# A change to a kernel

A Trainium2 kernel in raw Bass. Each change is traced through the code before it is run; then its result is given, and at the end why.

## The inputs

From the reference program:

~~~python
D_MODEL = 1024
BATCH = 1
SEQ = 256
DEPTH = 2
CHUNK = 64
N_MIXERS = 2
N_CONV_LAYERS = (DEPTH + 1) // 2
N_MLA_LAYERS = DEPTH // 2
CONV_WIDTH = 31
MLA_HEADS = 8
MLA_NOPE = 128
MLA_ROPE = 64
MLA_V = 128
MLA_Q_RANK = 384
MLA_KV_RANK = 256
ROPE_THETA = 10000.0
Q_BLOCK = 128
PEER_HEADS = 8
PEER_N_KEYS = 128
PEER_N_EXPERTS = PEER_N_KEYS * PEER_N_KEYS
PEER_D_QUERY = 256
PEER_TOPK = 16
PEER_TOKEN_BLOCK = 128
LN_EPS = 1e-5
RMS_EPS = 1e-6
DEEPNORM_ALPHA = (2 * DEPTH) ** 0.25
DEEPNORM_BETA = (8 * DEPTH) ** -0.25
kernel_name = 'hybrid_conv_mla_peer_deepnorm'
_drawn_inputs = setup_inputs
def setup_inputs(seed: int = 0) -> dict:
    key = jax.random.key(seed)
    ks = jax.random.split(key, 32)
    f32 = jnp.float32
    D, L, Lc, Lm = D_MODEL, DEPTH, N_CONV_LAYERS, N_MLA_LAYERS
    nrm = lambda k, shape, s: jax.random.normal(k, shape, f32) * s
    gain = lambda k, shape: 1.0 + 0.02 * jax.random.normal(k, shape, f32)
    x = jax.random.normal(ks[0], (BATCH, SEQ, D), f32)
    offsets = jax.random.randint(ks[1], (BATCH, 1), 0, 4096, dtype=jnp.int32)
    positions = offsets + jnp.arange(SEQ, dtype=jnp.int32)[None, :]
    return {
        'x': x,
        'positions': positions,
        'conv_w_in': nrm(ks[2], (Lc, D, 2 * D), D ** -0.5),
        'conv_b_in': nrm(ks[3], (Lc, 2 * D), 0.02),
        'conv_w_dw': nrm(ks[4], (Lc, CONV_WIDTH, D), CONV_WIDTH ** -0.5),
        'conv_b_dw': nrm(ks[5], (Lc, D), 0.02),
        'conv_ln_g': gain(ks[6], (Lc, D)),
        'conv_ln_b': nrm(ks[7], (Lc, D), 0.02),
        'conv_w_out': nrm(ks[8], (Lc, D, D), D ** -0.5 * DEEPNORM_BETA),
        'conv_b_out': nrm(ks[9], (Lc, D), 0.02),
        'mla_w_in': nrm(ks[10], (Lm, D, MLA_Q_RANK + MLA_KV_RANK + MLA_ROPE), D ** -0.5),
        'mla_q_norm': gain(ks[11], (Lm, MLA_Q_RANK)),
        'mla_kv_norm': gain(ks[12], (Lm, MLA_KV_RANK)),
        'mla_w_uq': nrm(ks[13], (Lm, MLA_Q_RANK, MLA_HEADS * (MLA_NOPE + MLA_ROPE)), MLA_Q_RANK ** -0.5),
        'mla_w_uk': nrm(ks[14], (Lm, MLA_KV_RANK, MLA_HEADS * MLA_NOPE), MLA_KV_RANK ** -0.5),
        'mla_w_uv': nrm(ks[15], (Lm, MLA_KV_RANK, MLA_HEADS * MLA_V), MLA_KV_RANK ** -0.5 * DEEPNORM_BETA),
        'mla_w_out': nrm(ks[16], (Lm, MLA_HEADS * MLA_V, D), (MLA_HEADS * MLA_V) ** -0.5 * DEEPNORM_BETA),
        'peer_w_q': nrm(ks[17], (L, D, PEER_HEADS * PEER_D_QUERY), D ** -0.5),
        'peer_sub_keys': nrm(ks[18], (L, 2, PEER_N_KEYS, PEER_D_QUERY // 2), (PEER_D_QUERY // 2) ** -0.5),
        'peer_u': nrm(ks[19], (L, PEER_N_EXPERTS, D), D ** -0.5),
        'peer_v': nrm(ks[20], (L, PEER_N_EXPERTS, D), DEEPNORM_BETA),
        'ln1_g': gain(ks[21], (L, D)),
        'ln1_b': nrm(ks[22], (L, D), 0.02),
        'ln2_g': gain(ks[23], (L, D)),
        'ln2_b': nrm(ks[24], (L, D), 0.02),
    }
def setup_inputs(seed=0):
    import zlib
    import numpy as np
    out = dict(_drawn_inputs(seed))
    spreads = {}
    factors = {'mla_q_norm': 8.0, 'mla_kv_norm': 8.0}
    for name, (base, spread) in spreads.items():
        noise = np.random.default_rng([zlib.crc32(name.encode()), seed]).standard_normal(out[name].shape)
        drawn = base * np.exp(spread * noise) if base else spread * noise
        out[name] = __import__('jax').numpy.asarray(drawn.astype(out[name].dtype))
    for name, factor in factors.items():
        out[name] = (out[name] * factor).astype(out[name].dtype)
    return out
~~~

## The kernel

This version passes the check below. Parts that the changes do not touch are left out, as marked.

~~~python
from contextlib import ExitStack
import concourse.bass as bass
from concourse import mybir
F32 = mybir.dt.float32
F32R = mybir.dt.float32r
F16 = mybir.dt.float16
I32 = mybir.dt.int32
U32 = mybir.dt.uint32
ACT = mybir.ActivationFunctionType
ALU = mybir.AluOpType
AX = mybir.AxisListType
P = 128
D = 1024
T = 256
HALVES = T // P
KD = D // P
DEPTH = 2
ALPHA = float((2 * DEPTH) ** 0.25)
LN_EPS = 1e-5
RMS_EPS = 1e-6
# ... lines 21 to 29 left out
NOPE, ROPE = 128, 64
Q_RANK, KV_RANK = 384, 256
KQ, KKV = Q_RANK // P, KV_RANK // P
# ... lines 33 to 35 left out
PH = 8
NKEYS = 128
TOPK = 16
HP = 2 * PH
LOWEST = -3.0e38
RING = 3
# ... lines 42 to 45 left out
TALL, WIDE = 4, 4
CANDS = TALL * TOPK + (TOPK - TALL) * WIDE
BATCH = 8
BATCHES = T // BATCH
PER_BATCH = 2
# ... lines 51 to 58 stand in the diff
    FIRST[_name], BLOCKS[_name] = _g, _n
    _g += _n
PROJECTED = {"conv_in": 0, "wq0": 2 * KD, "u0": 2 * KD + HP, "mla_in": 2 * KD + HP + NKEYS}
PROJECTED["wq1"] = PROJECTED["mla_in"] + BLOCKS["mla_in"]
PROJECTED["u1"] = PROJECTED["wq1"] + HP
PARTS = 2
PART = KD // PARTS
SPLITS_BEFORE = [PARTS + KD + HALVES * PARTS * _n for _n in range(2 * DEPTH - 1)]
C_BIN, C_BDW, C_LNG, C_LNB, C_TAPS = 0, 2 * KD, 3 * KD, 4 * KD, 5 * KD
CONV_COLS = 5 * KD + KD * TAPS
M_FREQ = KQ + KKV
MLA_COLS = KQ + KKV + 1
# ... lines 71 to 75 left out
def program(nc, x_rows, x_cols, positions, conv_par, mla_par, ln_par, keys, w_uq, w_uk, w_uv,
            blocks, out):
    with ExitStack() as ctx:
        def sb(name, shape, dtype=F32):
            return ctx.enter_context(nc.sbuf_tensor(name, shape, dtype))
        def sem(name):
            return ctx.enter_context(nc.semaphore(name))
# ... lines 83 to 92 left out
        ones = sb("ones", [P, P])
# ... lines 94 to 98 left out
        work = ctx.enter_context(nc.psum_tensor("work", [P, 4, 512], F32))
        y = ctx.enter_context(nc.psum_tensor("y", [P, 4, 512], F32))
        def room(slot, width, dtype=None):
            flat = big[:].rearrange("p b t -> p (b t)")[:, slot * T:slot * T + width]
            return flat if dtype is None else flat.bitcast(dtype)
# ... lines 104 to 123 left out
        rest = [room(92, NKEYS), room(95, NKEYS)]
# ... lines 125 to 130 left out
        match = room(96, 16 * T, F16).rearrange("p (s k i) -> p s k i", s=2, i=TOPK)
        picked = room(112, 16 * T, F16).rearrange("p (s k i) -> p s k i", s=2, i=TOPK)
        by8 = room(96, 8 * T, F16).rearrange("p (s k i) -> p s k i", s=2, i=8)
        by4 = room(104, 4 * T, F16).rearrange("p (s k i) -> p s k i", s=2, i=4)
        by2 = room(108, 2 * T, F16).rearrange("p (s k i) -> p s k i", s=2, i=2)
# ... lines 136 to 142 stand in the diff
        spare = room(17, T)
# ... lines 144 to 155 stand in the diff
        probsT = room(69, 2 * 3 * P).rearrange("p (s n) -> p s n", s=2)
        att_st = room(72, 64)
# ... lines 158 to 164 stand in the diff
        block_used = sem("block_used")
        emptied = sem("emptied")
        xT_in_ok = [sem(f"xT_input_in_{part}") for part in range(PARTS)]
        conv_par_in = sem("conv_parameters_in")
        keys_in = sem("keys_in")
# ... lines 170 to 174 left out
        consts = sem("constants_made")
# ... lines 176 to 214 left out
        lat_sq_ok = sem("latent_squares")
        rms_mm = sem("rms_sums")
        rms_var = sem("rms_variance")
        rms_std = sem("rms_std")
# ... lines 219 to 224 left out
        value_ok = [sem(f"values_copied_{half}") for half in range(HALVES)]
        q_turn_ok = sem("queries_turned")
# ... lines 227 to 233 left out
        att_h = sem("attention_out_high")
        att_l = sem("attention_out_low")
# ... lines 236 to 245 left out
        end_of = {name: FIRST[name] + BLOCKS[name] for name in FIRST}
        block = ctx.enter_context(nc.Block())
        @block.sync
        def _(sp):
            def load(name, c):
                slot = c % RING
                src = blocks[name[:-1] if name[-1] in "01" else name]
                if name[-1] in "01":
                    src = src[int(name[-1])]
                sp.dma_start(raw[:, slot, :], src[c - FIRST[name]]).then_inc(landed[slot], 16)
            for part in range(PARTS):
                ks = slice(PART * part, PART * (part + 1))
                sp.dma_start(xT_in[:, ks, :], x_cols[:, ks, :]).then_inc(xT_in_ok[part], 16)
# ... lines 259 to 268 left out
            for h in range(HALVES):
                sp.wait_ge(x_ready[h], 2 * DEPTH * (1, PARTS)[h])
                sp.dma_start(out[h], x[:, h, :]).then_inc(out_ok, 16)
            sp.wait_ge(out_ok, 16 * HALVES)
        def make_low(eng, ops, c):
            slot = c % RING
            eng.wait_ge(high_made, c + 1)
            ops.tensor_tensor(low[:, slot, :], raw[:, slot, :], high[:, slot, :].bitcast(F32),
                              ALU.subtract).then_inc(low_made[slot], 1)
        @block.gpsimd
        def _(pool):
# ... lines 280 to 282 left out
            nc.gpsimd.iota(iota[:], [[1, P]], base=0, channel_multiplier=0,
                           allow_small_or_imprecise_dtypes=True).then_inc(consts, 1)
            nc.gpsimd.memset(ident[:], 0.0).then_inc(pool_fill, 1)
            nc.gpsimd.memset(ones[:], 1.0).then_inc(consts, 1)
            nc.gpsimd.memset(padded[:, :, 0:PAD], 0.0).then_inc(consts, 1)
            pool.wait_ge(pool_fill, 1)
            nc.gpsimd.affine_select(out=ident[:], in_=ident[:], compare_op=ALU.not_equal, fill=1.0,
                                    base=0, pattern=[[-1, P]], channel_multiplier=1).then_inc(consts, 1)
            low_stage(0, FIRST["conv_out"] + RING)
            for w in range(2, TAPS):
# ... lines 293 to 296 left out
                nc.gpsimd.tensor_tensor(total, products[:, w - 2, :] if w < 4 else total, product,
                                        ALU.add).then_inc(pool_step, 1)
            pool.wait_ge(pool_step, TAPS - 2)
            nc.gpsimd.tensor_tensor(conv[:, POOL_CHUNK, :], pool_sums[:, 0, :], pool_sums[:, 1, :],
                                    ALU.add).then_inc(pool_conv, 1)
            for layer in range(DEPTH):
                low_stage(FIRST[f"wq{layer}"], FIRST[f"wq{layer}"] + RING)
                u0 = FIRST[f"u{layer}"]
                low_stage(u0 + RING, u0 + PICK_LOWS[0])
                low_stage(u0 + PICK_LOWS[1], u0 + EARLY + 4)
# ... lines 307 to 313 stand in the diff
                    low_stage(FIRST["mla_out"], end_of["mla_out"])
        @block.tensor
        def _(pe):
            def wait_low(c):
                pe.wait_ge(low_made[c % RING], c // RING + 1)
            def project_block(name, c, splits=None, release=False):
                first = FIRST[name]
                wait_low(c)
                s = bank = c % RING
                if name[0] == "u":
                    bank = bank_of(c - first)
                    if c >= first + BANKS:
                        pe.wait_ge(emptied, c - BANKS + 1 - first + PROJECTED[name])
                elif c >= first + RING:
                    pe.wait_ge(emptied, c - RING + 1 - first + PROJECTED[name])
                for k in range(KD):
                    if splits is not None and k % PART == 0:
                        wait_xT(splits + k // PART)
                    cols = slice(k * P, (k + 1) * P)
                    for n, (w, m) in enumerate(((high, xT_high), (high, xT_low), (low, xT_high))):
                        mm = nc.tensor.matmul(work[:, bank, 0:T], w[:, s, cols], m[:, k, :],
                                              start=(k == 0 and n == 0),
                                              stop=(k == KD - 1 and n == 2))
                    if release and k == RING - 1:
                        mm.then_inc(xT_free, 1)
                mm.then_inc(block_used, 1)
            def project(name, blocks=None, splits=None, skip=0):
                first = FIRST[name]
                lo, hi = first + skip, first + (blocks or BLOCKS[name])
                head = max(lo, min(hi, first + RING))
                for g in range(lo, head):
                    project_block(name, g, splits if g == first else None)
                for g in range(head, hi):
                    project_block(name, g)
            def combine_block(a_slot, s, start, stop, halves=range(HALVES)):
                for h in halves:
                    rows = slice(h * P, (h + 1) * P)
                    for n, (a, v) in enumerate(((xT_high, high), (xT_high, low), (xT_low, high))):
                        for m in range(2):
                            mm = nc.tensor.matmul(y[:, 2 * h + m, :], a[:, a_slot, rows],
                                                  v[:, s, m * 512:(m + 1) * 512],
                                                  start=(start and n == 0), stop=(stop and n == 2))
                if HALVES - 1 in halves:
                    mm.then_inc(block_used, 1)
# ... lines 358 to 367 stand in the diff
                last = end_of[name] - RING
                def wait_block(g):
                    wait_low(g)
                    wait_chunk(g - FIRST[name])
                for g in range(FIRST[name], last):
                    wait_block(g)
                    combine_block(g - FIRST[name], g % RING, g == FIRST[name], False)
                combine_last(range(KD - RING, KD), last, wait_block)
            def column_sums(bank, col, src, chunks):
                for n, k in enumerate(chunks):
                    mm = nc.tensor.matmul(work[:, bank, col:col + T], ones[:], src[:, k, :],
                                          start=(n == 0), stop=(n == len(chunks) - 1))
                return mm
            def turn_x(n):
                for h in range(HALVES):
                    for k in range(KD):
                        if h == 0 and k == 0:
                            pe.wait_ge(x_ready[0], n + 1)
                        elif h == 1 and k % PART == 0:
                            pe.wait_ge(x_ready[1], PARTS * n + k // PART + 1)
                        mm = nc.tensor.transpose(work[:, 2 * h + k // 4, (k % 4) * P:(k % 4 + 1) * P],
                                                 x[:, h, k * P:(k + 1) * P], ident[:])
                        if k % PART == PART - 1:
                            mm.then_inc(x_turned, 1)
# ... lines 392 to 395 left out
            pe.wait_ge(consts, 4)
# ... lines 397 to 399 left out
            for c, k in enumerate(PE_CHUNKS):
                pe.wait_ge(glu_ok, k + 1)
                for w in range(TAPS):
                    pe.wait_ge(diag_ok, c * TAPS + w + 1)
                    mm = nc.tensor.matmul(y[:, c, 0:T], diagonals[:, c, w, :], padded[:, k, w:w + T],
                                          start=(w == 0), stop=(w == TAPS - 1))
                mm.then_inc(pe_conv, 1)
            by_vector = [k for chunks in DVE_CHUNKS for k in chunks]
            order = by_vector[:2] + list(PE_CHUNKS) + by_vector[2:] + [POOL_CHUNK]
            for n, k in enumerate(order):
# ... lines 410 to 415 left out
                mm = chunk_sum(0, conv, k, n)
            mm.then_inc(stat_mm, 1)
            for k in range(KD):
                pe.wait_ge(sq_ok, k + 1)
                mm = chunk_sum(T, squares, k, k)
            mm.then_inc(stat_mm, 1)
# ... lines 422 to 433 stand in the diff
                        if j >= 4:
                            pe.wait_ge(small_ok, j - 3)
                        elif j < 3:
                            pe.wait_ge(emptied, PROJECTED["wq1"])
                        if j == 12:
                            pe.wait_ge(lat_ok, 2)
                            pe.wait_ge(w_ukv_in, 16 * 3)
                        w, chunks, k0 = (uq_w[:, j], KQ, 0) if j < 12 else (uk_w[:, j - 12], KKV, KQ)
                        for k in range(chunks):
                            mm = nc.tensor.matmul(work[:, j % 4, 0:T], w[:, k, :], latent_n[:, k0 + k, :],
                                                  start=(k == 0), stop=(k == chunks - 1))
                        mm.then_inc(small_mm, 1)
                    def att_scores(h):
                        if h >= 2:
                            pe.wait_ge(att_m, h - 1)
                        for q in range(HALVES):
                            n = (q + 1) * P
                            cols = slice(q * P, q * P + n)
# ... lines 452 to 462 stand in the diff
                        if h >= 1:
                            pe.wait_ge(att_c, h)
                        for q in range(3):
                            mm = nc.tensor.transpose(work[:, 2, q * P:(q + 1) * P],
                                                     probs[:, h % 2, q * P:(q + 1) * P], ident[:])
                        mm.then_inc(att_t, 1)
                    def att_mix(h):
# ... lines 470 to 473 left out
                        if h >= 1:
                            pe.wait_ge(att_l, h)
                        for q, key, start, stop in ((0, 0, True, True), (1, 0, True, False), (1, 1, False, True)):
                            mm = nc.tensor.matmul(work[:, 3, q * P:(q + 1) * P],
# ... lines 478 to 480 left out
                        mm.then_inc(att_o, 1)
                    pe.wait_ge(small_ok, 12 + HEADS)
                    pe.wait_ge(q_turn_ok, 1)
                    att_scores(0)
                    att_scores(1)
                    for h in range(HALVES):
                        for m in range(2):
                            for k in range(KKV):
                                mm = nc.tensor.matmul(y[:, 2 * h + m, :],
                                                      latent_n[:, KQ + k, h * P:(h + 1) * P],
# ... lines 491 to 512 stand in the diff
                project(f"u{layer}", 1)
                pe.wait_ge(emptied, PROJECTED[f"u{layer}"])
                pe.wait_ge(keys_in, 16 * (layer + 1))
                for h in range(HALVES):
                    for j in range(HP):
                        if j % 4 == 0 and h == 1:
                            pe.wait_ge(score_ok, 8 * layer + j // 4 + 1)
                        mm = nc.tensor.matmul(y[:, j // 4, (j % 4) * P:(j % 4 + 1) * P],
                                              queryT[:, j, h * P:(h + 1) * P], keysT[:, j % 2, :],
                                              start=True, stop=True)
                        if j % 4 == 3:
                            mm.then_inc(score_mm, 1)
                project(f"u{layer}", EARLY, skip=1)
                pe.wait_ge(chosen_ok, layer + 1)
                for q in range(3):
                    for h in range(HALVES):
                        n = 2 * q + h
                        mm = nc.tensor.transpose(y[:, n // 4, (n % 4) * P:(n % 4 + 1) * P],
                                                 chosen[:, q, h * P:(h + 1) * P], ident[:])
                mm.then_inc(chosen_mm, 1)
                def spread(b):
# ... lines 534 to 539 left out
                    for t in range(BATCH):
                        cols = slice(t % 4 * NKEYS, (t % 4 + 1) * NKEYS)
                        for part in range(2):
                            token = slice(t * NKEYS, (t + 1) * NKEYS)
                            mm = nc.tensor.matmul(y[:, 2 * q + t // 4, cols], onehots[:, q, 2, token],
                                                  onehots[:, q, part, token],
                                                  start=(part == 0), stop=(part == 1))
                    mm.then_inc(spread_ok, 1)
# ... lines 548 to 556 left out
                first = FIRST[v]
                def gathered(c):
                    wait_low(c)
                    pe.wait_ge(a_low, c + 1 - first + NKEYS * layer)
# ... lines 561 to 563 left out
                last = end_of[v] - RING
                def wait_both(g):
                    wait_low(g)
                    pe.wait_ge(a_low, g + 1 - FIRST[v] + NKEYS * layer)
                combine_last([g % RING for g in range(last, last + RING)], last, wait_both)
# ... lines 569 to 571 left out
        def _(act):
            A = nc.scalar.activation
            def load_table(function, n):
                A(warm[:, n:n + 1], ones[:, 0:1], function)
            def make_high(c):
                slot = c % RING
                act.wait_ge(landed[slot], 16 * (c // RING + 1))
                if c >= RING:
                    act.wait_ge(block_used, c - RING + 1)
                A(high[:, slot, :], raw[:, slot, :], ACT.Copy).then_inc(high_made, 1)
            def project(name, empty, first=0):
                g0 = FIRST[name]
                for c in range(g0 + first, end_of[name]):
                    act.wait_ge(block_used, c + 1)
                    make_high(c + RING)
                    empty(c - g0, c % RING)
            def ln_rows(n, rows=None):
                for r in rows or range(LN_ROWS[n]):
                    act.dma_start(aux[:, r * D:(r + 1) * D],
                                  ln_par[n, r:r + 1, :].to_broadcast([P, D])).then_inc(ln_in[n], 16)
# ... lines 592 to 599 left out
            def split_xT(n):
                for h in range(HALVES):
                    for part in range(PARTS):
                        act.wait_ge(x_turned, PARTS * (HALVES * n + h) + part + 1)
# ... lines 604 to 607 left out
            for part in range(PARTS):
                if part > 0:
                    make_high(0)
                    act.wait_ge(xT_in_ok[part], 16)
                ks = slice(PART * part, PART * (part + 1))
                A(xT_high[:, ks, :], xT_in[:, ks, :], ACT.Copy).then_inc(xT_hi_ok, 1)
# ... lines 614 to 616 left out
            act.wait_ge(consts, 4)
            def diagonal(n):
                c, w = n // TAPS, n % TAPS
                at = C_TAPS + PE_CHUNKS[c] * TAPS + w
                A(diagonals[:, c, w, :], ident[:], ACT.Identity,
                  scale=conv_p[:, at:at + 1]).then_inc(diag_ok, 1)
            for t in range(2 * KD):
# ... lines 624 to 631 left out
                dst = value_gate if gate else value
                A(dst[:, chunk, :], work[:, t % RING, 0:T], ACT.Sigmoid if gate else ACT.Identity,
                  bias=bias).then_inc(emptied, 1)
# ... lines 635 to 638 left out
            for w in range(TAPS):
# ... lines 640 to 642 left out
                A(products[:, w % PRODUCTS, :], padded[:, POOL_CHUNK, w:w + T], ACT.Identity,
                  bias=bias, scale=tap(POOL_CHUNK, w)).then_inc(product_ok, 1)
# ... lines 645 to 652 left out
            for k in range(KD):
                act.wait_ge(mean_ok, k + 1)
                A(squares[:, k, :], conv[:, k, :], ACT.Square).then_inc(sq_ok, 1)
            load_table(ACT.Sqrt, 0)
            act.wait_ge(cvar_ok, 1)
            A(std_c, var_c, ACT.Sqrt).then_inc(cstd_ok, 1)
            load_table(ACT.Silu, 1)
            for k in range(KD + 1):
                if k < KD:
                    act.wait_ge(norm_ok, k + 1)
                    A(squares[:, k, :], conv[:, k, :], ACT.Silu,
                      bias=conv_p[:, C_LNB + k:C_LNB + k + 1],
                      scale=conv_p[:, C_LNG + k:C_LNG + k + 1]).then_inc(silu_ok, 1)
                if k > 0:
                    act.wait_ge(silu_ok, k)
                    A(xT_high[:, k - 1, :], squares[:, k - 1, :], ACT.Copy).then_inc(xT_hi_ok, 1)
            for c in range(FIRST["conv_out"], end_of["conv_out"] - RING):
                make_high(c + RING)
            for layer in range(DEPTH):
                if layer == 1:
                    split_xT(1)
                    for dst, src in ((pos_i, positions.to_broadcast([P, T])), (mla_p, mla_par)):
                        act.dma_start(dst, src).then_inc(mla_par_in, 16)
                    between = [lambda j=j: act.dma_start(uq_w[:, j:j + 4], w_uq[:, j:j + 4]
                                                         ).then_inc(w_uq_in, 16) for j in (0, 4, 8)]
                    between += [lambda j=j: act.dma_start(uk_w[:, j:j + 4], w_uk[:, j:j + 4]
                                                          ).then_inc(w_ukv_in, 16) for j in (0, 4)]
                    between.append(lambda: act.dma_start(uv_w, w_uv).then_inc(w_ukv_in, 16))
                    def empty(t, bank):
# ... lines 682 to 704 stand in the diff
                        dst = queries[:, j, :] if j < 12 else keys_n[:, j - 12, :]
                        A(dst, work[:, j % 4, 0:T], ACT.Copy).then_inc(small_ok, 1)
                    def exps(h):
                        act.wait_ge(att_m, h + 1)
                        for q in range(HALVES):
                            cols = slice(q * P, q * P + (q + 1) * P)
                            n = 4 * (h % 2) + q
                            mm = A(probs[:, h % 2, cols], probs[:, h % 2, cols], ACT.Exp,
                                   bias=att_st[:, n:n + 1], scale=SCALE,
                                   accum_out=att_st[:, 8 + n:9 + n])
                        mm.then_inc(att_e, 1)
                    def emptyo(h):
                        act.wait_ge(att_o, h + 1)
                        A(xT_high[:, h, :], work[:, 3, 0:T],
                          ACT.Copy).then_inc(att_h, 1)
                    load_table(ACT.Exp, 2)
                    exps(0)
                    act.wait_ge(value_mm, 2)
                    A(values[:, 1, :], y[:, 2:4, :].rearrange("p b n -> p (b n)"),
                      ACT.Copy).then_inc(value_ok[1], 1)
                    for h in range(HEADS):
# ... lines 726 to 733 stand in the diff
                    queryT[:, t, :], work[:, bank, 0:T], ACT.Copy).then_inc(emptied, 1))
                u0 = FIRST[f"u{layer}"]
                act.wait_ge(block_used, u0 + 1)
                make_high(u0 + RING)
                for n in range(HALVES * HP // 4):
                    act.wait_ge(score_mm, 8 * layer + n + 1)
                    A(scores[:, 4 * n:4 * n + 4, :].rearrange("p j n -> p (j n)"), y[:, n % 4, :],
                      ACT.Copy).then_inc(score_ok, 1)
                def gelu(n):
                    bank = work[:, bank_of(n), 0:T]
                    if n < EARLY:
                        A(big[:, n, :], bank, ACT.Gelu).then_inc(emptied, 1)
# ... lines 746 to 749 left out
                    A(bank[:, 0:here], bank[:, 0:here], ACT.Gelu).then_inc(late_ok, 1)
# ... lines 751 to 753 left out
                for n in range(EARLY):
                    if n == EXP_AT:
                        act.wait_ge(expo_in, layer + 1)
                        A(cand_v, cand_v, ACT.Exp).then_inc(expo_ok, 1)
# ... lines 758 to 762 left out
                def place(b):
                    done = EARLY + PER_BATCH * b
                    act.wait_ge(spread_ok, batches_before(layer) + b + 1)
                    A(big[:, done:, b * BATCH:(b + 1) * BATCH], spread_gates(b)[:, done:, :],
                      ACT.Copy, scale=1.0 / GATE_SCALE).then_inc(placed, 1)
# ... lines 768 to 775 left out
                def a_hi(c):
                    A(xT_high[:, c % RING, :], big[:, c - v0, :], ACT.Copy).then_inc(a_high, 1)
# ... lines 778 to 784 left out
                act.wait_ge(emptied, PROJECTED[f"u{layer}"] + NKEYS)
# ... lines 786 to 792 left out
        def _(dve):
            V = nc.vector
            count = [0]
            def step(ins):
                count[0] += 1
                ins.then_inc(v_step, 1)
                dve.wait_ge(v_step, count[0])
# ... lines 800 to 807 left out
            def layer_norm(n, end, bias_in=False):
                dve.wait_ge(ln_in[n], 16 * LN_ROWS[n])
                for h in range(HALVES):
# ... lines 811 to 830 left out
                    for part in range(parts):
                        cols = slice(part * D // parts, (part + 1) * D // parts)
# ... lines 833 to 843 left out
            def select(layer):
# ... lines 845 to 861 left out
                rows = HALVES * PH
                dve.wait_ge(v_step, count[0])
                for a, b, at, high_ in ((0, TALL, 0, TOPK), (TALL, TOPK, TALL * TOPK, WIDE)):
                    shape = [P, rows, b - a, high_]
# ... lines 866 to 875 left out
                shape = [P, rows, TOPK]
# ... lines 877 to 935 left out
            def scale_onehots(layer, b):
                q = b % 2
                for part in range(2):
                    ins = V.tensor_tensor(
# ... lines 940 to 1003 left out
            for part in range(PARTS):
                ks = slice(PART * part, PART * (part + 1))
                dve.wait_ge(xT_hi_ok, part + 1)
                V.tensor_tensor(xT_low[:, ks, :], xT_in[:, ks, :], xT_high[:, ks, :].bitcast(F32),
                                ALU.subtract).then_inc(xT_lo_ok, 1)
            dve.wait_ge(consts, 4)
            V.tensor_copy(iota16[:], iota[:])
            dve.wait_ge(conv_par_in, 16)
            def glu(k):
                dve.wait_ge(emptied, 2 * k + 2)
                V.tensor_tensor(padded[:, k, PAD:PAD + T], value[:, k, :], value_gate[:, k, :],
                                ALU.mult).then_inc(glu_ok, 1)
            for g, chunks in enumerate(DVE_CHUNKS):
# ... lines 1017 to 1019 left out
                for w in range(TAPS):
                    if g == 1 and w in GLU_AT:
                        glu(GLU_AT[w])
                    for k, total in zip(chunks, sums):
# ... lines 1024 to 1028 left out
                        else:
                            ins = V.scalar_tensor_tensor(conv[:, k, :] if w == TAPS - 1 else total,
# ... lines 1031 to 1042 left out
            for k in range(KD):
                V.tensor_tensor(conv[:, k, :], conv[:, k, :], mean_c, ALU.subtract).then_inc(mean_ok, 1)
            dve.wait_ge(stat_mm, 2)
            V.tensor_scalar(var_c, work[:, 3, T:2 * T], 1.0 / D, LN_EPS, ALU.mult,
                            ALU.add).then_inc(cvar_ok, 1)
            dve.wait_ge(cstd_ok, 1)
            step(V.reciprocal(rstd_c, std_c))
            for k in range(KD + 2):
                if k < KD:
                    V.tensor_tensor(conv[:, k, :], conv[:, k, :], rstd_c, ALU.mult).then_inc(norm_ok, 1)
                if k >= 2:
                    dve.wait_ge(xT_hi_ok, PARTS + k - 1)
                    V.tensor_tensor(xT_low[:, k - 2, :], squares[:, k - 2, :],
                                    xT_high[:, k - 2, :].bitcast(F32),
                                    ALU.subtract).then_inc(xT_lo_ok, 1)
            dve.wait_ge(x_in, 16 * HALVES)
            dve.wait_ge(ln_in[0], 16 * LN_ROWS[0])
            for h in range(HALVES):
                last = V.scalar_tensor_tensor(x[:, h, :], x[:, h, :], ALPHA, aux[:, 2 * D:3 * D],
# ... lines 1062 to 1064 left out
            for layer in range(DEPTH):
                if layer == 1:
# ... lines 1067 to 1069 left out
                    step(V.tensor_scalar(angle, angle, mla_p[:, M_FREQ:M_FREQ + 1], None, ALU.mult))
                    big_half = 1.5 * 2.0 ** 23
                    step(V.tensor_scalar(turns, angle, 0.15915494309189535, big_half, ALU.mult, ALU.add))
                    step(V.tensor_scalar(turns, turns, big_half, None, ALU.subtract))
                    step(V.tensor_scalar(turns_hi, turns, 1.0 / 4096, big_half, ALU.mult, ALU.add))
                    step(V.tensor_scalar(turns_hi, turns_hi, big_half, 4096.0, ALU.subtract, ALU.mult))
                    step(V.tensor_tensor(turns_lo, turns, turns_hi, ALU.subtract))
                    for part in TWO_PI_PARTS:
                        for k in (turns_hi, turns_lo):
                            step(V.scalar_tensor_tensor(angle, k, -part, angle, ALU.mult, ALU.add))
                    step(V.tensor_scalar(angle, angle, 3.1415925, -3.1415925, ALU.min, ALU.max))
                    step(V.tensor_scalar(spare, angle, -1.0, None, ALU.mult))
# ... lines 1082 to 1094 stand in the diff
                                                          mla_p[:, k:k + 1], rms[:, part, :],
# ... lines 1096 to 1121 stand in the diff
                            dve.wait_ge(att_t, h - 1)
                        step(V.tensor_tensor(probs[:, h % 2, :], work[:, h % 2, 0:3 * P], mask, ALU.add))
                        n = 4 * (h % 2)
                        V.tensor_reduce(att_st[:, 20:21], probs[:, h % 2, 0:P], AX.X, ALU.max)
                        step(V.tensor_reduce(att_st[:, 21:22], probs[:, h % 2, P:3 * P], AX.X, ALU.max))
                        V.tensor_scalar(att_st[:, n:n + 2], att_st[:, 20:22], -SCALE, None,
                                        ALU.mult).then_inc(att_m, 1)
                    def normalise(h):
                        dve.wait_ge(att_e, h + 1)
                        n = 4 * (h % 2)
                        step(V.reciprocal(att_st[:, 24:26], att_st[:, 8 + n:10 + n]))
                        V.tensor_scalar(probs[:, h % 2, 0:P], probs[:, h % 2, 0:P], att_st[:, 24:25],
                                        None, ALU.mult)
                        V.tensor_scalar(probs[:, h % 2, P:3 * P], probs[:, h % 2, P:3 * P],
                                        att_st[:, 25:26], None, ALU.mult).then_inc(att_p, 1)
                    def copies(h):
# ... lines 1138 to 1140 left out
                        V.tensor_copy(probsT[:, h % 2, :], work[:, 2, 0:3 * P]).then_inc(att_c, 1)
                    def out_low(h):
                        dve.wait_ge(att_h, h + 1)
                        V.tensor_tensor(xT_low[:, h, :], work[:, 3, 0:T],
                                        xT_high[:, h, :].bitcast(F32), ALU.subtract).then_inc(att_l, 1)
# ... lines 1146 to 1164 left out
def _two_pi_parts():
    import math
    parts, rest = [6.28125], 2 * math.pi - 6.28125
    for _ in range(2):
        scale = 2.0 ** (10 - math.floor(math.log2(rest)))
# ... lines 1170 to 1173 left out
def kernel(x, positions, conv_w_in, conv_b_in, conv_w_dw, conv_b_dw, conv_ln_g, conv_ln_b,
# ... lines 1175 to 1187 left out
    def stationary(w):
        n = w.shape[1] // P
        return w.reshape(KD, P, n, P).transpose(2, 1, 0, 3).reshape(n, P, KD * P)
    def per_channel(v):
        return v.reshape(-1, P).T
    xr = arr["x"][0]
    w_in = arr["conv_w_in"][0]
    conv_in = stationary(w_in).reshape(2, KD, P, D).transpose(1, 0, 2, 3).reshape(2 * KD, P, D)
    conv_par = np.concatenate(
        [per_channel(arr["conv_b_in"][0]), per_channel(arr["conv_b_dw"][0]),
         per_channel(arr["conv_ln_g"][0]), per_channel(arr["conv_ln_b"][0]),
         arr["conv_w_dw"][0].reshape(TAPS, KD, P).transpose(2, 1, 0).reshape(P, KD * TAPS)], axis=1)
    w = arr["mla_w_in"][0]
# ... lines 1201 to 1210 stand in the diff
    w_uv = arr["mla_w_uv"][0].reshape(KKV, P, D).transpose(1, 0, 2)
    freq = (1.0 / (np.float32(10000.0) ** (np.arange(0, ROPE, 2, dtype=np.float32)
                                           / np.float32(ROPE)))).astype(np.float32)
    mla_par = np.concatenate([per_channel(arr["mla_q_norm"][0]), per_channel(arr["mla_kv_norm"][0]),
                              np.tile(freq, 4)[:, None]], axis=1)
    ln_par = np.stack([np.stack([arr["ln1_g"][0], arr["ln1_b"][0], arr["conv_b_out"][0]]),
                       np.stack([arr["ln2_g"][0], arr["ln2_b"][0], arr["ln2_b"][0]]),
                       np.stack([arr["ln1_g"][1], arr["ln1_b"][1], arr["ln1_b"][1]]),
                       np.stack([arr["ln2_g"][1], arr["ln2_b"][1], arr["ln2_b"][1]])])
    experts = NKEYS * NKEYS
# ... lines 1221 to 1248 left out
~~~

## The check

Each version is built for the chip and then run in the instruction-level simulator with its race detector on. The run must end, and the outputs must be finite and agree with the reference within bounds. A version can fail by a data race, a semaphore race, a deadlock, NaN or inf, wrong values, a read of memory that it has not written, or a refusal by the build. The simulator fills memory that was never written with NaN and refuses most reads of bytes that still belong to an earlier tile. The race detector takes semaphore waits and drains, with what follows from them, as order. Queue order serves between TensorE's matmuls and transposes, except in the row-tile case below; on another engine it does not order a compute instruction's write after an earlier compute instruction's read, whatever the distance. It also counts as data races, when nothing orders them, two engines on one PSUM bank and 32-partition quadrant, reads included; two matmuls from different row tiles of one tiling mode into one bank and quadrant; and two Pool instructions in which different Q7 cores both read or both write the same 16 partitions, the cores being counted from each operand's start partition. A wait on an engine's compute instruction covers its earlier compute instructions. Most reads of SBUF or PSUM bytes last written under another tensor's name are refused, padding included.

## Change 1, to the kernel above

~~~diff
--- before.py
+++ after.py
@@ -51,8 +51,9 @@
 GATE_SCALE = 2.0 ** 15
 assert EARLY + PER_BATCH * BATCHES <= NKEYS
 DIAGONALS = 2
+OUT_LAG = 2
 STREAM = [("conv_in", 2 * KD), ("conv_out", KD), ("wq0", HP), ("u0", NKEYS), ("v0", NKEYS),
-          ("mla_in", KQ + KKV + 2), ("mla_out", KD), ("wq1", HP), ("u1", NKEYS), ("v1", NKEYS)]
+          ("mla_in", KQ + KKV + 1), ("mla_out", KD), ("wq1", HP), ("u1", NKEYS), ("v1", NKEYS)]
 FIRST, BLOCKS = {}, {}
 _g = 0
 for _name, _n in STREAM:
@@ -136,7 +137,7 @@
         onehots = aux[:].bitcast(F16).rearrange("p (s q n) -> p s q n", s=2, q=3)
         chosen = aux[:, 16 * P:16 * P + 3 * T].rearrange("p (q t) -> p q t", q=3)
         latent = room(0, (KQ + KKV) * T).rearrange("p (k t) -> p k t", t=T)
-        k_rot = room(5, 2 * T).rearrange("p (s t) -> p s t", s=2)
+        k_rot = room(5, T).rearrange("p (s t) -> p s t", s=1)
         lat_sq = room(7, (KQ + KKV) * T).rearrange("p (k t) -> p k t", t=T)
         pos_i = room(12, T, I32)
         angle, turns, turns_hi, turns_lo = (room(13 + n, T) for n in range(4))
@@ -144,12 +145,12 @@
         cosT, sinT = room(18, T), room(19, T)
         rms = room(20, 2 * T).rearrange("p (s t) -> p s t", s=2)
         latent_n = room(22, (KQ + KKV) * T).rearrange("p (k t) -> p k t", t=T)
-        k_turned = room(27, 2 * T).rearrange("p (s t) -> p s t", s=2)
+        k_turned = room(27, T).rearrange("p (s t) -> p s t", s=1)
         mla_p = room(29, MLA_COLS)
         mask = room(30, 3 * P)
         queries = room(32, 12 * T).rearrange("p (j t) -> p j t", t=T)
         q_turned = room(44, 4 * T).rearrange("p (j t) -> p j t", t=T)
-        turn_tmp = room(48, 2 * T).rearrange("p (s t) -> p s t", s=2)
+        turn_tmp = room(50, 4 * T).rearrange("p (j t) -> p j t", t=T)
         keys_n = room(50, HEADS * T).rearrange("p (j t) -> p j t", t=T)
         values = room(58, HALVES * D).rearrange("p (h n) -> p h n", n=D)
         probs = room(66, 2 * 3 * P).rearrange("p (s n) -> p s n", s=2)
@@ -158,7 +159,7 @@
         uq_w = room(74, 12 * KQ * P).rearrange("p (j k c) -> p j k c", k=KQ, c=P)
         uk_w = room(92, HEADS * KKV * P).rearrange("p (j k c) -> p j k c", k=KKV, c=P)
         uv_w = room(100, KKV * D).rearrange("p (k n) -> p k n", n=D)
-        k_masked = room(108, 4 * 2 * T).rearrange("p (q s t) -> p q s t", q=4, s=2)
+        k_masked = room(108, 2 * T).rearrange("p (q t) -> p q t", q=2)
         landed = [sem(f"block_landed_{s}") for s in range(RING)]
         high_made = sem("high_made")
         low_made = [sem(f"low_made_{s}") for s in range(RING)]
@@ -307,7 +308,7 @@
                 if layer == 0:
                     low_stage(FIRST["mla_in"], end_of["mla_in"])
                     nc.gpsimd.memset(mask, 0.0).then_inc(pool_fill, 1)
-                    nc.gpsimd.memset(room(108, 4 * 2 * T), 0.0).then_inc(consts, 1)
+                    nc.gpsimd.memset(k_masked, 0.0).then_inc(consts, 1)
                     pool.wait_ge(pool_fill, 2)
                     nc.gpsimd.memset(mask[0:CHUNK, CHUNK:P], MASKED).then_inc(consts, 1)
                     nc.gpsimd.memset(mask[0:CHUNK, 3 * P - CHUNK:3 * P], MASKED).then_inc(consts, 1)
@@ -358,10 +359,10 @@
                 return mm
             def combine_last(a_slots, g0, wait_block):
                 for h in range(HALVES):
-                    for n in range(RING):
+                    for n in range(len(a_slots)):
                         if h == 0:
                             wait_block(g0 + n)
-                        mm = combine_block(a_slots[n], (g0 + n) % RING, False, n == RING - 1, (h,))
+                        mm = combine_block(a_slots[n], (g0 + n) % RING, False, n == len(a_slots) - 1, (h,))
                     if h == 0:
                         mm.then_inc(y_half, 1)
             def combine_all(name, wait_chunk):
@@ -422,12 +423,13 @@
             combine_all("conv_out", lambda k: wait_xT(PARTS + k + 1))
             for layer in range(DEPTH):
                 if layer == 1:
-                    project("mla_in", BLOCKS["mla_in"] - 1,
-                            splits=SPLITS_BEFORE[1] + (HALVES - 1) * PARTS + 1)
+                    project("mla_in", KQ + 1, splits=SPLITS_BEFORE[1] + (HALVES - 1) * PARTS + 1)
                     pe.wait_ge(lat_sq_ok, 1)
-                    column_sums(3, 0, lat_sq, range(KQ))
+                    column_sums(3, 0, lat_sq, range(KQ)).then_inc(rms_mm, 1)
+                    project("mla_in", skip=KQ + 1)
+                    pe.wait_ge(lat_sq_ok, 2)
+                    pe.wait_ge(rms_var, 1)
                     column_sums(3, T, lat_sq, range(KQ, KQ + KKV)).then_inc(rms_mm, 1)
-                    project("mla_in", skip=BLOCKS["mla_in"] - 1)
                     pe.wait_ge(lat_ok, 1)
                     pe.wait_ge(w_uq_in, 16 * 3)
                     for j in range(12 + HEADS):
@@ -452,11 +454,8 @@
                             rows = slice(q * P, (q + 1) * P)
                             nc.tensor.matmul(work[:, h % 2, cols], queries[:, 4 + h, rows],
                                              keys_n[:, h, 0:n], start=True, stop=False)
-                            for s in range(2):
-                                mm = nc.tensor.matmul(work[:, h % 2, cols],
-                                                      q_turned[:, 2 * (h // 4) + s, rows],
-                                                      k_masked[:, h % 4, s, 0:n],
-                                                      start=False, stop=(s == 1))
+                            mm = nc.tensor.matmul(work[:, h % 2, cols], q_turned[:, h // 2, rows],
+                                                  k_masked[:, h % 2, 0:n], start=False, stop=True)
                         mm.then_inc(att_s, 1)
                     def att_out(h):
                         pe.wait_ge(att_p, h + 1)
@@ -491,22 +490,23 @@
                                                       uv_w[:, k, m * 512:(m + 1) * 512],
                                                       start=(k == 0), stop=(k == KKV - 1))
                         mm.then_inc(value_mm, 1)
-                    first, last = FIRST["mla_out"], end_of["mla_out"] - RING
+                    first, last = FIRST["mla_out"], end_of["mla_out"] - OUT_LAG
                     for h in range(HEADS):
                         att_out(h)
                         if h + 2 < HEADS:
                             att_scores(h + 2)
-                        if 1 <= h and first + h - 1 < last:
-                            pe.wait_ge(att_h, h)
-                            pe.wait_ge(att_l, h)
-                            wait_low(first + h - 1)
-                            combine_block(h - 1, (first + h - 1) % RING, h == 1, False)
+                        if h >= OUT_LAG:
+                            k = h - OUT_LAG
+                            pe.wait_ge(att_h, k + 1)
+                            pe.wait_ge(att_l, k + 1)
+                            wait_low(first + k)
+                            combine_block(k, (first + k) % RING, k == 0, False)
                         att_mix(h)
                     def wait_head(g):
                         pe.wait_ge(att_h, g - first + 1)
                         pe.wait_ge(att_l, g - first + 1)
                         wait_low(g)
-                    combine_last(range(KD - RING, KD), last, wait_head)
+                    combine_last(range(KD - OUT_LAG, KD), last, wait_head)
                 turn_x(2 * layer)
                 project(f"wq{layer}", splits=SPLITS_BEFORE[2 * layer] + (HALVES - 1) * PARTS + 1)
                 pe.wait_ge(emptied, PROJECTED[f"u{layer}"] - RING + 1)
@@ -682,23 +682,28 @@
                         dst = latent[:, t, :] if t < KQ + KKV else k_rot[:, t - KQ - KKV, :]
                         A(dst, work[:, bank, 0:T], ACT.Copy).then_inc(emptied, 1)
                     g0 = FIRST["mla_in"]
+                    def rms_root(part):
+                        act.wait_ge(rms_var, part + 1)
+                        A(rms[:, part, :], rms[:, part, :], ACT.Sqrt).then_inc(rms_std, 1)
+                    load_table(ACT.Sqrt, 0)
                     for t in range(BLOCKS["mla_in"]):
-                        if t == BLOCKS["mla_in"] - 1:
-                            load_table(ACT.Sqrt, 0)
-                            act.wait_ge(rms_var, 1)
-                            A(rms[:], rms[:], ACT.Sqrt).then_inc(rms_std, 1)
+                        if t == KQ + 1:
+                            rms_root(0)
                         act.wait_ge(block_used, g0 + t + 1)
                         empty(t, (g0 + t) % RING)
-                        if t == KQ + KKV - 1:
-                            act.wait_ge(emptied, PROJECTED["mla_in"] + t + 1)
-                            A(lat_sq[:], latent[:], ACT.Square).then_inc(lat_sq_ok, 1)
+                        for last, ks in ((KQ - 1, slice(0, KQ)), (KQ + KKV - 1, slice(KQ, KQ + KKV))):
+                            if t == last:
+                                act.wait_ge(emptied, PROJECTED["mla_in"] + t + 1)
+                                A(lat_sq[:, ks], latent[:, ks], ACT.Square).then_inc(lat_sq_ok, 1)
                         make_high(g0 + t + RING)
                         if t < len(between):
                             between[t]()
+                    rms_root(1)
                     act.dma_start(keysT, keys[1]).then_inc(keys_in, 16)
                     ln_rows(2)
                     act.wait_ge(ang_ok, 1)
-                    A(sinT, angle, ACT.Sin)
+                    A(sinT[0:P // 2], angle[0:P // 2], ACT.Sin)
+                    A(sinT[P // 2:P], angle[P // 2:P], ACT.Sin, scale=-1.0)
                     A(cosT, turns, ACT.Sin).then_inc(trig_ok, 1)
                     for j in range(12 + HEADS):
                         act.wait_ge(small_mm, j + 1)
@@ -726,8 +731,8 @@
                         if h + 1 < HEADS:
                             exps(h + 1)
                         emptyo(h)
-                        if 1 <= h and h - 1 + RING < KD:
-                            make_high(FIRST["mla_out"] + h - 1 + RING)
+                        if OUT_LAG <= h and h - OUT_LAG + RING < KD:
+                            make_high(FIRST["mla_out"] + h - OUT_LAG + RING)
                 std(2 * layer, range(FIRST[f"wq{layer}"], FIRST[f"wq{layer}"] + RING))
                 split_xT(2 * layer)
                 project(f"wq{layer}", lambda t, bank: A(
@@ -1082,13 +1087,11 @@
                     step(V.tensor_tensor(spare, spare, angle, ALU.max))
                     V.tensor_scalar(turns, spare, -1.0, 1.5707963267948966, ALU.mult,
                                     ALU.add).then_inc(ang_ok, 1)
-                    dve.wait_ge(rms_mm, 1)
-                    V.tensor_scalar(rms[:, 0, :], work[:, 3, 0:T], 1.0 / Q_RANK, RMS_EPS,
-                                    ALU.mult, ALU.add)
-                    V.tensor_scalar(rms[:, 1, :], work[:, 3, T:2 * T], 1.0 / KV_RANK, RMS_EPS,
-                                    ALU.mult, ALU.add).then_inc(rms_var, 1)
-                    dve.wait_ge(rms_std, 1)
-                    for part, ks in ((0, range(KQ)), (1, range(KQ, KQ + KKV))):
+                    for part, ks, rank in ((0, range(KQ), Q_RANK), (1, range(KQ, KQ + KKV), KV_RANK)):
+                        dve.wait_ge(rms_mm, part + 1)
+                        V.tensor_scalar(rms[:, part, :], work[:, 3, part * T:(part + 1) * T], 1.0 / rank,
+                                        RMS_EPS, ALU.mult, ALU.add).then_inc(rms_var, 1)
+                        dve.wait_ge(rms_std, part + 1)
                         step(V.reciprocal(rms[:, part, :], rms[:, part, :]))
                         for k in ks:
                             last = V.scalar_tensor_tensor(latent_n[:, k, :], latent[:, k, :],
@@ -1096,26 +1099,23 @@
                                                           ALU.mult, ALU.mult)
                         last.then_inc(lat_ok, 1)
                     def turn(dst, src, n):
-                        for s in range(n):
-                            a, b = src[:, 2 * s, :], src[:, 2 * s + 1, :]
-                            V.tensor_tensor(turn_tmp[:, 0, :], b, sinT, ALU.mult)
-                            V.tensor_tensor(turn_tmp[:, 1, :], a, sinT, ALU.mult)
-                            V.tensor_tensor(dst[:, 2 * s, :], a, cosT, ALU.mult)
-                            step(V.tensor_tensor(dst[:, 2 * s + 1, :], b, cosT, ALU.mult))
-                            V.tensor_tensor(dst[:, 2 * s, :], dst[:, 2 * s, :], turn_tmp[:, 0, :],
-                                            ALU.subtract)
-                            step(V.tensor_tensor(dst[:, 2 * s + 1, :], dst[:, 2 * s + 1, :],
-                                                 turn_tmp[:, 1, :], ALU.add))
+                        half = P // 2
+                        shape = [half, n, T]
+                        tmp = turn_tmp[:, 0:n]
+                        for a, b in ((slice(0, half), slice(half, P)), (slice(half, P), slice(0, half))):
+                            V.tensor_tensor(tmp[a], src[b], sinT[b].unsqueeze(1).to_broadcast(shape),
+                                            ALU.mult)
+                        step(V.tensor_tensor(dst, src, cosT.unsqueeze(1).to_broadcast([P, n, T]), ALU.mult))
+                        return V.tensor_tensor(dst, dst, tmp, ALU.add)
                     dve.wait_ge(trig_ok, 1)
-                    turn(k_turned, k_rot, 1)
+                    step(turn(k_turned, k_rot, 1))
                     dve.wait_ge(consts, 4 + 3)
                     for q in range(4):
                         rows = slice(32 * q, 32 * (q + 1))
-                        last = V.tensor_copy(k_masked[rows, q, :, :], k_turned[rows, :, :])
+                        last = V.tensor_copy(k_masked[rows, q % 2, :], k_turned[rows, 0, :])
                     step(last)
                     dve.wait_ge(small_ok, 4)
-                    turn(q_turned, queries, 2)
-                    V.memset(att_st[:, 16:17], 0.0).then_inc(q_turn_ok, 1)
+                    turn(q_turned, queries[:, 0:4], 4).then_inc(q_turn_ok, 1)
                     def maxima(h):
                         dve.wait_ge(att_s, h + 1)
                         if h >= 2:
@@ -1201,10 +1201,10 @@
     half = ROPE // 2
     r0 = Q_RANK + KV_RANK
     mla_in = stationary(np.concatenate(
-        [w[:, :r0], np.tile(w[:, r0:r0 + half], 4), np.tile(w[:, r0 + half:r0 + ROPE], 4)], axis=1))
+        [w[:, :r0], np.tile(w[:, r0:r0 + half], 2), np.tile(w[:, r0 + half:r0 + ROPE], 2)], axis=1))
     uq = arr["mla_w_uq"][0].reshape(Q_RANK, HEADS, NOPE + ROPE)
-    rot = [uq[:, 4 * g:4 * g + 4, NOPE + half * s:NOPE + half * (s + 1)].reshape(Q_RANK, P)
-           for g in range(2) for s in range(2)]
+    rot = [np.concatenate([uq[:, 2 * g:2 * g + 2, NOPE + half * s:NOPE + half * (s + 1)].reshape(Q_RANK, P // 2)
+                           for s in range(2)], axis=1) for g in range(4)]
     uq = np.stack(rot + [uq[:, h, :NOPE] for h in range(HEADS)])
     w_uq = uq.reshape(12, KQ, P, P).transpose(2, 0, 1, 3)
     w_uk = arr["mla_w_uk"][0].reshape(KKV, P, HEADS, P).transpose(1, 2, 0, 3)
~~~

### Trace

1. Hunks in order.
- OUT_LAG = 2; `mla_in` goes from KQ+KKV+2 = 7 to KQ+KKV+1 = 6 blocks.
- k_rot and k_turned shrink to one slot of T; turn_tmp moves from `room(48, 2 * T)` to `room(50, 4 * T)`; k_masked becomes [P, 2, T] at slot 108.
- The Pool memset covers k_masked; combine_last takes `len(a_slots)`.
- PE splits the rms sums into two parts in PSUM bank 3, the second between the latent blocks and the small projections.
- att_scores uses one rope matmul; the output projection lags two heads.
- ACT takes squares and roots per part and writes sinT in halves with opposite signs; make_high follows OUT_LAG.
- DVE handles rms per part; turn is rewritten with cross-half products; q_turn_ok moves to the last add.
- Host weights are regrouped.

2. Block counts. The w slice is 640 + 64 + 64 = 768 columns, so stationary gives 6 blocks, matching the stream. `project("mla_in", KQ + 1, ...)` runs blocks 0..3: head = first+3, then block 3. With skip=4, lo = head = first+4, so blocks 4 and 5 follow. make_high at t=0..5 produces g0+3..g0+8, and g0+6..8 are the first three mla_out blocks. The counts agree.

3. Could ACT hang at t=4 in rms_root(0)? It needs rms_var 1, which needs rms_mm 1, which needs PE blocks 0..3 and lat_sq_ok 1. ACT gives the squares at t=2 and the high part of block 3 at t=0; block 3's wait for emptied is met at t=0. DVE reaches the rms work after the angle chain, whose ang_ok increment waits on nothing ACT does later in the printed lines. PE blocks 4 and 5 come from make_high at t=1 and t=2, and their bank releases come from t=1 and t=2. No cycle shows.

4. Bank 3 between the two sums. PE waits `pe.wait_ge(rms_var, 1)` before column_sums(3, T), so DVE's read of columns 0:T is complete before the second write. That pair is closed by that wait. DVE's read of T:2T waits rms_mm 2.

5. Who protects that second DVE read from the next PE write to bank 3? After the sums PE waits `pe.wait_ge(lat_ok, 1)` and w_uq_in, then runs j. Bank is `j % 4`, so j=3 writes `work[:, 3, 0:T]`. Its waits: `if j >= 4` is false, `elif j < 3` is false, `j == 12` is false. So only what came earlier applies: lat_ok 1, w_uq_in 48, and at j=0..2 `emptied` up to PROJECTED["wq1"].
Before the change, a single rms_var increment covered both reads and lat_ok 1 followed it. Now the loop raises lat_ok to 1 at the end of part 0, and only in the next trip does DVE wait rms_mm 2 and read `work[:, 3, part * T:(part + 1) * T]`. emptied is raised by ACT at t=5, before rms_root(1), so it does not imply rms_var 2 either. Nothing orders DVE's part 1 read with PE's j=3 matmul in the same bank and all four quadrants. The Trainium skill's PSUM page makes such an overlap of two engines a collision, disjoint columns included. This is an unordered pair: a data race.

6. turn_tmp at slot 50. It spans slots 50..53; `keys_n = room(50, HEADS * T)` spans 50..57, so turn_tmp is exactly keys_n[:, 0:4]. Is turn finished before ACT writes keys_n? DVE runs `turn(k_turned, k_rot, 1)` after trig_ok, then `dve.wait_ge(small_ok, 4)` and `turn(q_turned, queries[:, 0:4], 4)`, writing tmp and reading it in `V.tensor_tensor(dst, dst, tmp, ALU.add)`, which raises q_turn_ok.
ACT at j=12 waits small_mm 13 only and writes keys_n[:, 0, :]. PE at j=12 waits small_ok 9, lat_ok 2 and w_ukv_in; lat_ok 2 is raised by DVE before either turn. q_turn_ok is waited on by PE only after the loop of 20 (`pe.wait_ge(small_ok, 12 + HEADS)` then `pe.wait_ge(q_turn_ok, 1)`). So ACT's writes at j=12..15 have no order against DVE's writes and reads of tmp. A second data race, again on every schedule as far as ordering goes; if ACT is late in fact, DVE could also overwrite keys.

7. The rest of turn. For a = low half: tmp[0:64] = src[64:128] * sinT[64:128]; sinT's upper half holds Sin(-angle), so tmp = -b sin, and the add gives a cos - b sin. For a = high: b cos + a sin. Both SBUF inputs of each multiply start in the same quadrant, so the Vector page's hang pattern is not met. The step on the cos product waits for the earlier products before the add. Arithmetic is right.

8. Rope matching. Copies send rows 32q to k_masked index q % 2: index 0 holds quadrants 0 and 2, index 1 holds 1 and 3. rot[g] holds heads 2g, 2g+1 first halves, then second halves, so head h uses `h // 2` and `h % 2`. Rows elsewhere stay zero from the memset, waited on by consts 7. Consistent.

9. Output lag. h=2..7 combine k=0..5, and combine_last handles 6 and 7 with stop at n=1. ACT's make_high at h=2..6 makes blocks 3..7 and h=7 is excluded by 8 < KD being false. At h=2 it waits block_used for block 0, whose combine needs att_h 1 and att_l 1, already reachable. No hang.

10. Removed memset of att_st column 16: the printed reads lie within columns 0..13 and 20..25, so column 16 has no printed reader. Harmless.

11. Weighing. Values, counts and progress hold. Two orderings are missing: PE's j=3 matmul against DVE's second variance read in bank 3, met first, and ACT's keys_n writes against DVE's turn_tmp in slots 50..53. Both lie in fully printed lines and need no unlucky timing for a detector that goes by waits. The forecast is a data race, reported in the attention layer.

Verdict before the run: it fails with a data race (chance of passing: 4 in 100).

### Result

The version failed with a data race.

~~~text
PsumBankConflict: PSUM bank conflict (core 0): DVE READ(work) and the earlier PE WRITE(work) both use PSUM bank 3, partitions 0-31, and nothing orders them: the earlier instruction is PE instruction #6291 and engine DVE is only synchronized with PE instructions through #6281.
Prior Instruction I-9220 :  PE Matmult out=[dt.float32@work_set+1536:[[2048, 128], [1, 256]]] in=[dt.float32@big_set+5632:[[32768, 128], [1, 256]], dt.float32@big_set+20096:[[32768, 128], [1, 128]]] start_tensor_calc=True stop_tensor_calc=False tile_size=(128, 128) tile_position=(0, 0) 
Current Instruction I-21496 : DVE TensorScalarPtr wait:S[rms_sums]>=2 out=[dt.float32@big_set+5376:[[32768, 128], [1, 256]]] in=[dt.float32@work_set+1792:[[2048, 128], [1, 256]], 0.00390625, 0.000001] op0=AluOpType.mult reverse0=False op1=AluOpType.add reverse1=False apply_transpose=False is_tensor_scalar_addr=False is_scalar_tensor_tensor=False is_tensor_tensor_scan=False negate_second_output=False  update:S[rms_variance]++1
Prior Instruction Traceback:
  File 
~~~

## Trying a fix

Step 5 found it: PE's j=3 matmul writes bank 3 at work+1536, and the DVE read of work+1792, after rms_sums 2, has no order with it. PE needs rms_var 2 there. Step 6's turn_tmp and keys_n overlap needs separate, dead space.

~~~diff
--- before.py
+++ after.py
@@ -151,5 +151,5 @@
         queries = room(32, 12 * T).rearrange("p (j t) -> p j t", t=T)
         q_turned = room(44, 4 * T).rearrange("p (j t) -> p j t", t=T)
-        turn_tmp = room(50, 4 * T).rearrange("p (j t) -> p j t", t=T)
+        turn_tmp = room(7, 4 * T).rearrange("p (j t) -> p j t", t=T)
         keys_n = room(50, HEADS * T).rearrange("p (j t) -> p j t", t=T)
         values = room(58, HALVES * D).rearrange("p (h n) -> p h n", n=D)
@@ -438,4 +438,6 @@
                         elif j < 3:
                             pe.wait_ge(emptied, PROJECTED["wq1"])
+                        else:
+                            pe.wait_ge(rms_var, 2)
                         if j == 12:
                             pe.wait_ge(lat_ok, 2)
~~~

The else branch is j=3 alone; DVE raises rms_var 2 from rms_mm 2 and rms_std 1, both independent of j=3, so no cycle arises. Slots 7 to 10 hold lat_sq, whose last PE reads precede rms_mm 2, awaited by DVE before either turn. Later slot users likely follow the attention waits. The main risk is another ordering fault hidden behind these, perhaps through a left-out line. Chance of passing: 86 in 100.

The patched version passed the check.

The run confirms that the two hunks together leave a version that passes, though it was not run on a chip. No run tested `turn_tmp` at `room(7, 4 * T)` alone. The new wait cures the bank fault and keeps the two-part sums. It gives up any overlap of j = 3 and later projections with DVE's second variance read. The forecast's remark on later slot users rests on left-out lines.

## Why change 1 failed

The deciding rule, stated with the check and in the Trainium skill's PSUM page, is that two engines on one bank and quadrant need an order, even at disjoint columns. Before the change both variance reads preceded `rms_var` and the first `lat_ok`, so `pe.wait_ge(lat_ok, 1)` protected the bank.

On a chip an actual overlap raises `PSUM_COLLISION` and can return wrong variances. Whether these two overlap in time is not run.

The trace in hindsight. Step 5 decided the case, and the message names the pair it found.

Step 6's second fault is not settled by the message or by the passing run, because no version with only the bank fault mended was run. The code supports it: `q_turn_ok` is waited on only after all 20 projections. Step 6's closing clause has the timing the wrong way round: a late ACT writes `keys_n` after `tmp` is used up, and the keys are overwritten when ACT writes them first and DVE's product into `turn_tmp` comes later. The patched version does not have this overlap. `room(7, 4 * T)` occupies slots 7 to 10, inside `lat_sq`, whose last reads are covered by `rms_mm` 2.

To carry over. When one engine's accesses to a PSUM bank are split into parts or moved, recheck every wait that ordered them against another engine's accesses, including a wait on a semaphore raised further on, as `lat_ok` is here: the same count may now follow only the first part while a later access to the bank is still to come.
